# A change to a kernel

A Trainium2 kernel in raw Bass. Each change is traced through the code before it is run; then its result is given, and at the end why.

## The inputs

From the reference program:

~~~python
D_MODEL = 1024
BATCH = 1
SEQ = 1024
DEPTH = 1
DEC_BATCH = 8
DEC_SEQ = 16
PAST_LEN = 256
CHUNK = 64
HEAD_DIM = 64
ATTN_SCALE = HEAD_DIM ** -0.5
NEG_INF = -1e30
EPS = 1e-6
A_HEADS = 8
A_WIDTH = A_HEADS * HEAD_DIM
A_BACK_CHUNKS = 8
A_PAST = A_BACK_CHUNKS * CHUNK
A_BAND = (A_BACK_CHUNKS + 1) * CHUNK
REL_CLIP = 256
REL_SIZE = (CHUNK - 1) + REL_CLIP + 1
B_HEADS = 8
B_KV_HEADS = 2
B_GROUP = B_HEADS // B_KV_HEADS
B_WIDTH = B_HEADS * HEAD_DIM
B_KV_WIDTH = B_KV_HEADS * HEAD_DIM
B_WINDOW = 128
B_BACK_CHUNKS = B_WINDOW // CHUNK
B_PAST = B_BACK_CHUNKS * CHUNK
B_BAND = (B_BACK_CHUNKS + 1) * CHUNK
MIX_WIDTH = A_WIDTH + B_WIDTH
IN_WIDTH = 3 * A_WIDTH + B_WIDTH + 2 * B_KV_WIDTH
PEER_HEADS = 8
N_KEYS = 128
N_EXPERTS = N_KEYS * N_KEYS
PEER_TOPK = 16
D_KEY = 256
D_HALF = D_KEY // 2
PEER_BLOCK = 128
kernel_name = "hymba_chunk_band_swa_peer_stream_step"
_drawn_inputs = setup_inputs
def setup_inputs(seed: int = 0) -> dict:
    key = jax.random.key(seed)
    ks = jax.random.split(key, 20)
    f32 = jnp.float32
    la = min(A_PAST, PAST_LEN)
    lb = min(B_WINDOW, PAST_LEN)
    def nrm(k, shape, scale):
        return jax.random.normal(k, shape, f32) * scale
    return {
        "x_prompt": nrm(ks[0], (BATCH, SEQ, D_MODEL), 1.0),
        "x_sample": nrm(ks[1], (DEC_BATCH, DEC_SEQ, D_MODEL), 1.0),
        "cache_a_k": nrm(ks[2], (DEPTH, DEC_BATCH, la, A_HEADS, HEAD_DIM), 1.0),
        "cache_a_v": nrm(ks[3], (DEPTH, DEC_BATCH, la, A_HEADS, HEAD_DIM), 1.0),
        "cache_b_k": nrm(ks[4], (DEPTH, DEC_BATCH, lb, B_KV_HEADS, HEAD_DIM), 1.0),
        "cache_b_v": nrm(ks[5], (DEPTH, DEC_BATCH, lb, B_KV_HEADS, HEAD_DIM), 1.0),
        "norm1_g": 1.0 + nrm(ks[6], (DEPTH, D_MODEL), 0.02),
        "w_in": nrm(ks[7], (DEPTH, D_MODEL, IN_WIDTH), D_MODEL ** -0.5),
        "rel_bias": nrm(ks[8], (DEPTH, A_HEADS, REL_SIZE), 0.1),
        "sinks": nrm(ks[9], (DEPTH, B_HEADS), 0.5),
        "out_norm_a_g": 1.0 + nrm(ks[10], (DEPTH, A_WIDTH), 0.02),
        "out_norm_b_g": 1.0 + nrm(ks[11], (DEPTH, B_WIDTH), 0.02),
        "w_out": nrm(ks[12], (DEPTH, MIX_WIDTH, D_MODEL), MIX_WIDTH ** -0.5),
        "norm2_g": 1.0 + nrm(ks[13], (DEPTH, D_MODEL), 0.02),
        "w_query": nrm(ks[14], (DEPTH, D_MODEL, PEER_HEADS * D_KEY), D_MODEL ** -0.5),
        "sub_keys": nrm(ks[15], (DEPTH, PEER_HEADS, 2, N_KEYS, D_HALF), D_HALF ** -0.5),
        "expert_u": nrm(ks[16], (DEPTH, N_EXPERTS, D_MODEL), D_MODEL ** -0.5),
        "expert_v": nrm(ks[17], (DEPTH, N_EXPERTS, D_MODEL), PEER_HEADS ** -0.5),
        "norm_f_g": 1.0 + nrm(ks[18], (D_MODEL,), 0.02),
    }
def setup_inputs(seed=0):
    import zlib
    import numpy as np
    out = dict(_drawn_inputs(seed))
    spreads = {}
    factors = {'out_norm_a_g': 9.629, 'out_norm_b_g': 9.61, 'norm2_g': 8.95, 'norm_f_g': 8.414}
    for name, (base, spread) in spreads.items():
        noise = np.random.default_rng([zlib.crc32(name.encode()), seed]).standard_normal(out[name].shape)
        drawn = base * np.exp(spread * noise) if base else spread * noise
        out[name] = __import__('jax').numpy.asarray(drawn.astype(out[name].dtype))
    for name, factor in factors.items():
        out[name] = (out[name] * factor).astype(out[name].dtype)
    return out
~~~

## The kernel

This version passes the check below. Parts that the changes do not touch are left out, as marked.

~~~python
import concourse.bass as bass
from concourse import mybir
from concourse.alu_op_type import AluOpType as ALU
from contextlib import ExitStack
F32 = mybir.dt.float32
U32 = mybir.dt.uint32
BF16 = mybir.dt.bfloat16
ACT = mybir.ActivationFunctionType
AX_X = mybir.AxisListType.X
P = 128
D = 1024
KD = D // P
HD = 64
H = 8
AW = H * HD
NT_PROMPT = 8
NT = 9
W_IN = 3 * AW + AW + 4 * HD
A_BLK = 5
A_KEYS = A_BLK * P
B_KEYS = 2 * P
STREAMS = 8
FR = 16
CA = 256
CB = 128
EPS = 1e-6
SCALE = HD ** -0.5
NEG = -1e30
LOWEST = -3.0e38
NKEYS = 128
TOPK = 16
ROWS = [TOPK // (i + 1) for i in range(TOPK)]
CAND = sum(ROWS)
SLOTS = H * TOPK
RING = 10
FIRST_BLOCK = 4
QSP = 2
FOURS = SLOTS // 4
COLLECT_AT, SQUARES_AT, FINISH_AT = 0, 4, 5
STEP_LENGTH = {"halves": 4, "sums": 6, "best": 3, "experts": 6}
SELECTION = []
# ... lines 42 to 78 stand in the diff
slot, spent = 0, 0
for s in SELECTION:
    while slot < 7 and spent >= FIRST_SHARE[slot]:
        slot, spent = slot + 1, 0
    FIRST_AT[slot][spent >= FIRST_LEAD[slot]].append(s)
    spent += STEP_LENGTH[s[0]]
ARENA = 56000
V_RING, VB_RING = 6, 3
Z_IN = 3 * AW + P
BLOCKS = (0, 1, 3, 4, 2)
PIECES = range(5)
FILL = ((2, 4), (2, 4), (4, 2), (2, 4), (2, 2), (2, 2), (2, 2), (2, 2))
FILL_SAMPLE = ((2, 6), (2, 6), (2, 6), (2, 6), (2, 6), (0, 0), (0, 0), (0, 0))
def fill(t, m, behind):
    counts = FILL if t + 1 < NT_PROMPT else FILL_SAMPLE
    first = sum(sum(c) for c in counts[:m]) + (counts[m][0] if behind else 0)
    return [(i // KD, i % KD) for i in range(first, first + counts[m][behind])]
def ends(t, m, behind):
    return [k for k, j in fill(t, m, behind) if j == KD - 1]
OUT_ORDER = ((1, 0, 2), (1, 1, 3), (0, 0, 6), (0, 1, 7))
OUT_ORDER_SAMPLE = ((1, 0, 0), (1, 1, 1), (0, 0, 6), (0, 1, 7))
S_A, S_B = slice(0, CA + FR), slice(CA + 2 * FR, CA + 3 * FR + CB)
S_KEYS = S_B.stop
class Chain:
    def __init__(self, eng, sem):
# ... lines 104 to 108 left out
    def mark(self, ins):
        ins.then_inc(self.sem, 1)
        self.n += 1
# ... lines 112 to 117 left out
def invert_rms(dve, ch, r, squares, tmp, width):
    v, q = tmp[:, 0, :], tmp[:, 1, :]
    ch.mark(dve.tensor_scalar(v, squares, 1.0 / width, EPS, ALU.mult, ALU.add))
    ch.mark(dve.reciprocal(r, r))
    ch.settle()
    ch.mark(dve.tensor_tensor(q, r, r, ALU.mult))
    ch.settle()
    ch.mark(dve.tensor_tensor(q, q, v, ALU.mult))
    ch.settle()
    ch.mark(dve.tensor_scalar(q, q, -0.5, 1.5, ALU.mult, ALU.add))
    ch.settle()
    ch.mark(dve.tensor_tensor(r, r, q, ALU.mult))
    ch.settle()
def build(nc, ins, outs):
# ... lines 132 to 134 left out
    h_dram = nc.dram_tensor("h_scratch", (NT * P, D), F32, kind="Internal").ap()
    ctx = ExitStack()
    with ctx:
        def sem(name):
            return ctx.enter_context(nc.semaphore(name))
        PS = ctx.enter_context(nc.psum_tensor("PS", [P, 8, 512], F32))
        ident_t = ctx.enter_context(nc.sbuf_tensor("ident", [P, P], F32))
        ident = ident_t[:, :]
# ... lines 143 to 163 left out
        w_out_sb = carve(KD, D)
# ... lines 165 to 185 left out
        x_2 = carve(D)
# ... lines 187 to 208 left out
        x_sb = [carve(D), carve(D), x_2]
# ... lines 210 to 217 left out
        Q_FIRST, K_FIRST = 2, 3
# ... lines 219 to 286 left out
        uv = [arena_t[:, RING_AT + 2 * D * ((r + FIRST_BLOCK) % RING):][:, 0:2 * D] for r in range(RING)]
        assert STATE_AT == RING_AT + 2 * D * RING
        def carve_parts():
            return [carve(D // 2).bitcast(BF16) for _ in range(3)]
        top[0] = STATE_AT
        hb_1, hb_2 = carve(D), carve(D)
        parts_1 = carve_parts()
        top[0] += D // 2
        gf_bc = carve(D)
        expert_T1 = carve(SLOTS).bitcast(U32)
        gate_T1 = carve(SLOTS)
        a_dot = [carve(4) for _ in range(2)]
        a_gelu = [carve(4) for _ in range(2)]
        wz = [carve(4, 63) for _ in range(2)]
        assert top[0] <= ROWS_AT, (top[0], ROWS_AT)
        top[0] = ROWS_AT
        hb_0 = carve(D)
        s_sb = carve(8, P)
        x2 = carve(D)
        qT2 = carve(2 * QSP, P)
        s_left = carve(P)
        g2_bc = carve(D)
        x2T = carve(KD, P)
        x2T_flat = x2T.rearrange("p a b -> p (a b)")
        parts_0 = carve_parts()
        rank = carve(CAND)
        shared = carve(TOPK * CAND + 2 * H * CAND)
# ... lines 314 to 320 stand in the diff
        c_left = s_left[:, 0:CAND]
        fv = carve(H, TOPK)
        fi_u = carve(H, TOPK).bitcast(U32)
        fi = carve(H, TOPK)
        eidx = carve(SLOTS)
        gate = carve(SLOTS)
        expert_T = [carve(SLOTS).bitcast(U32), expert_T1]
        gate_T = [carve(SLOTS), gate_T1]
        gden = carve(H)
        pick = carve(P // 2).bitcast(BF16)
        ss2 = carve(2)
        rstd2 = carve(2)
        newton2 = carve(2, 1)
        hb = [hb_0, hb_1, hb_2]
        parts = [parts_0, parts_1]
        ACC, Q_BANK, K_BANK = 0, 6, 7
        g2_in = sem("g2_in")
        gf_in = sem("gf_in")
        h_in = [sem(f"h_in{p}") for p in range(3)]
        rank_ready = sem("rank_ready")
        zeros_ready = sem("zeros_ready")
        pick_ready = sem("pick_ready")
        ss2_ready = sem("ss2_ready")
        rms2_ready = sem("rms2_ready")
        x2_ready = sem("x2_ready")
        split_ready = sem("split_ready")
        x2T_psum = sem("x2T_psum")
# ... lines 348 to 351 left out
        key_ready = sem("key_ready")
# ... lines 353 to 357 left out
        turn_psum = sem("turn_psum")
        gate_T_ready = sem("gate_T_ready")
        routed = sem("routed")
# ... lines 361 to 374 left out
        with nc.Block() as block:
            @block.sync
            def _(sp):
# ... lines 378 to 428 left out
                for t in range(NT_PROMPT):
                    if t >= 4:
                        store_kv(t)
                    if t >= 1:
                        store_h(t - 1)
                        if t + 2 < NT:
                            rows = x_prompt[(t + 2) * P:(t + 3) * P, :] if t + 2 < NT_PROMPT else x_sample
                            sp.dma_start(x_sb[(t + 2) % 3], rows).then_inc(x_in[(t + 2) % 3], 16)
                    if t + 2 < NT:
# ... lines 438 to 444 left out
                sp.wait_ge(proj_psum, 5 * NT)
                sp.dma_start(g2_bc, g2[0:1, :].broadcast_to([P, D])).then_inc(g2_in, 16)
# ... lines 447 to 472 left out
                sp.dma_start(gf_bc, gf[0:1, :].broadcast_to([P, D])).then_inc(gf_in, 16)
                for t in range(NT):
                    if t >= 1:
                        store(t - 1)
                        if t + 2 < NT:
# ... lines 478 to 480 left out
                store(NT - 1)
                sp.wait_ge(y_stored, 16 * NT)
            @block.gpsimd
            def _(pool):
                ch = Chain(pool, pool_chain)
                ch.mark(pool.memset(ident, 0.0))
# ... lines 487 to 489 left out
                pool.affine_select(out=ident, in_=ident, compare_op=ALU.not_equal, fill=1.0, base=0,
# ... lines 491 to 507 left out
                for t in range(1, NT):
# ... lines 509 to 514 left out
                ch.mark(pool.memset(pick, 0.0))
                ch.settle()
                for i, z in enumerate(wz):
# ... lines 518 to 522 left out
                for t in range(NT):
                    pool.wait_ge(routed, t + 1)
                    for o in range(SLOTS):
# ... lines 526 to 528 left out
                        if n == 0:
                            pool.wait_ge(do_psum, STREAMS)
                            pool.wait_ge(ssq_psum, NT)
                        if n == RING - FIRST_BLOCK:
                            pool.wait_ge(wo_psum, 4 * NT)
                        if n >= RING and (n - RING) % 4 == 0:
                            pool.wait_ge(four_used, (n - RING) // 4 + 1)
                        pool.indirect_dma_start(
                            out=uv[r], out_offset=None, in_=experts,
                            in_offset=bass.IndirectOffsetOnAxis(ap=expert_T[t % 2][:, tok:tok + 1], axis=0))\
                            .then_inc(uv_in[r], 16)
            @block.scalar
            def _(act):
                def norm(t):
# ... lines 543 to 547 left out
                    act.activation(rstd[:, 0:1], ss[:, 0:1], ACT.Sqrt, bias=eps, scale=1.0 / D).then_inc(rms_ready, 1)
                def piece(t, k):
# ... lines 550 to 559 left out
                    elif c == 4:
                        act.activation(vb_ring[t % VB_RING], PS[:, UNIT, P:2 * P], ACT.Copy, scale=scale)
                        act.activation(z[:, 3 * AW:Z_IN], PS[:, UNIT, 0:P], ACT.Copy, scale=scale).then_inc(z_ready, 1)
                    else:
                        at = {0: 0, 1: AW, 3: 2 * AW}[c]
                        act.activation(z[:, at:at + AW], PS[:, UNIT, :], ACT.Copy, scale=scale).then_inc(z_ready, 1)
                def queries(t):
                    for i, (bank, half) in enumerate(((0, 0), (PT, 1))):
# ... lines 568 to 604 left out
                def stream(b):
                    for r in range(2):
                        s = sc_s[2 * (b % 2) + r]
                        for g, cols in enumerate((S_A, S_B)):
# ... lines 609 to 622 left out
                def stream_normalise(b):
                    q = b % 2
                    act.wait_ge(drcp_ready, b + 1)
                    for r in range(2):
                        for g, cols in enumerate((S_A, S_B)):
                            w, c = sc_s[2 * q + r][:, cols], 4 * q + 2 * g + r
                            act.activation(w, w, ACT.Copy, scale=rcp[:, c:c + 1]).then_inc(dp_ready, 1)
                def route(t, step, k=0):
                    p = t % 2
                    queries_in, keys_in = (Q_FIRST, K_FIRST) if t == 0 else (Q_BANK, K_BANK)
                    if step == "norm":
                        act.wait_ge(h_in[t % 3], 16 * (t // 3) + 16)
                        act.activation(x2 if t else x2T_flat, hb[t % 3], ACT.Square, accum_out=ss2[:, 0:1]).then_inc(ss2_ready, 1)
                        act.wait_ge(ss2_ready, t + 1)
                        act.activation(rstd2[:, 0:1], ss2[:, 0:1], ACT.Sqrt, bias=eps, scale=1.0 / D)\
                           .then_inc(rms2_ready, 1)
                    if step == "x2T":
                        act.wait_ge(x2T_psum, t + 1)
                        act.copy(x2T_flat, flat(PT if t == 0 else Q_BANK)).then_inc(x2T_ready, 1)
                    if step == "q":
                        act.wait_ge(q_psum, 4 * t + k + 1)
                        act.copy(qT2.rearrange("p a b -> p (a b)"), PS[:, queries_in, :]).then_inc(q_ready, 1)
                    if step == "keys":
                        act.wait_ge(key_psum, 4 * t + k + 1)
                        if t == 0 and k == 0:
                            act.wait_ge(h_stored, 16 * NT_PROMPT)
                        if 4 * t + k >= 2:
                            act.wait_ge(halves_done, 4 * t + k - 1)
                        at = 4 * (k % 2)
                        act.copy(s_sb[:, at:at + 4, :].rearrange("p a b -> p (a b)"), PS[:, keys_in, :])\
                           .then_inc(key_ready, 1)
                    if step == "gates":
                        act.wait_ge(g_shift, t + 1)
                        act.activation(gate, gate, ACT.Exp).then_inc(g_exp, 1)
                    if step == "turned":
                        act.wait_ge(turn_psum, 2 * t + 2)
                        act.copy(gate_T[p], PS[:, keys_in, 0:P]).then_inc(gate_T_ready, 1)
                        act.wait_ge(gate_T_ready, t + 1)
                def squares(t):
                    act.wait_ge(acc_free, t + 1)
                    act.wait_ge(split_ready, 3 * min(t + 3, NT))
                    act.wait_ge(x2T_psum, min(t + 3, NT))
                    act.activation(x2, hb[t % 3], ACT.Square, accum_out=ss2[:, 1:2]).then_inc(ssf_ready, 1)
                    act.wait_ge(ssf_ready, t + 1)
                    act.activation(rstd2[:, 1:2], ss2[:, 1:2], ACT.Sqrt, bias=eps, scale=1.0 / D)\
                       .then_inc(rmsf_ready, 1)
                act.wait_ge(ident_ready, 2)
                norm(0)
# ... lines 671 to 673 left out
                norm(1)
                for t in range(NT_PROMPT):
# ... lines 676 to 690 left out
                    if t + 1 == NT_PROMPT:
                        route(0, "norm")
                    out_rms(t)
                    if t + 2 < NT:
                        norm(t + 2)
                route(0, "x2T")
                stream(0)
                stream_normalise(0)
                route(0, "q", 0)
                for b in range(STREAMS):
                    if b + 1 < STREAMS:
                        stream(b + 1)
                    stream_turned(b)
                    if b < 4:
                        route(0, "keys", b)
                    if b + 1 < STREAMS:
                        stream_normalise(b + 1)
                    if b < 3:
                        route(0, "q", b + 1)
                output(NT_PROMPT, 0, OA)
                output(NT_PROMPT, 1, OB_SAMPLE)
                route(0, "gates")
                out_rms(NT_PROMPT)
                route(0, "turned")
# ... lines 715 to 729 stand in the diff
                        if n >= 2:
                            act.wait_ge(four_used, n - 1)
                        for g in range(4):
                            tok = 32 * g + f
                            act.activation(wz[n % 2][:, g, 31:32], a_gelu[n % 2][:, g:g + 1], ACT.Copy,
                                           scale=gate_T[t % 2][:, tok:tok + 1]).then_inc(wgt_ready, 1)
                squares(NT - 1)
            @block.vector
            def _(dve):
                ch = Chain(dve, dve_chain)
                def norm(t):
                    dve.wait_ge(rms_ready, t + 1)
                    if t:
                        dve.wait_ge(z_ready, 5 * t)
                    invert_rms(dve, ch, rstd[:, 0:1], ss[:, 0:1], newton[:, :, 0:1], D)
                    dve.sem_inc(rstd_ready, 1)
                def keys(t):
                    slot = slice(t * P, (t + 1) * P)
                    k_to = k_all[:, :, slot] if t < NT_PROMPT else k_new
                    dve.wait_ge(qkT_psum, 4 * t + 2)
                    dve.tensor_copy(k_to, PS[:, 1, :].rearrange("p (a b) -> p a b", a=4)).then_inc(kT_ready, 1)
                    dve.wait_ge(qkT_psum, 4 * t + 4)
                    dve.tensor_copy(kb_all[:, slot] if t < NT_PROMPT else kb_new, PS[:, SSQ, 0:P]).then_inc(kT_ready, 1)
                def out_rms(t):
# ... lines 754 to 788 left out
                def normalise(t, m):
                    w, pair = width(t, m), slice(2 * m, 2 * m + 2)
                    dve.wait_ge(e_ready, 2 * (8 * t + m) + 2)
                    if m >= 4:
                        dve.wait_ge(es_ready, 4 * t + m - 3)
                        ch.mark(dve.tensor_tensor(den[:, pair], den[:, pair], es[:, 2 * m - 8:2 * m - 6], ALU.add))
                        ch.settle()
                    ch.mark(dve.reciprocal(rcp[:, pair], den[:, pair]))
# ... lines 797 to 800 left out
                def stream(b):
# ... lines 802 to 805 left out
                    for r in range(2):
                        for g, (cols, floor) in enumerate(((S_A, LOWEST), (S_B, sink_sb[:, H + r:H + r + 1]))):
# ... lines 808 to 816 left out
                def stream_reciprocals(b):
# ... lines 818 to 820 left out
                    ch.mark(dve.tensor_tensor(den[:, 4 * q + 2:4 * q + 4], den[:, 4 * q + 2:4 * q + 4], es[:, 2 * q:2 * q + 2],
# ... lines 822 to 824 left out
                def dot(t, o):
# ... lines 826 to 829 left out
                    if n >= 8 and n % 4 == 0:
                        dve.wait_ge(gelu_ready, n // 4 - 1)
                    dve.tensor_tensor_reduce(uv[r][:, 0:D], uv[r][:, 0:D], xb(n), 1.0, 0.0, ALU.mult, ALU.add,
                                             a_dot[(n // 4) % 2][:, n % 4:n % 4 + 1]).then_inc(dots_ready, 1)
                def top16(values, left, src, idx):
                    ch.mark(dve.max(values[:, 0:8], src))
                    ch.settle()
                    ch.mark(dve.match_replace(left, values[:, 0:8], src, LOWEST))
                    ch.mark(dve.max_index(idx[:, 0:8], values[:, 0:8], src))
                    ch.settle()
                    ch.mark(dve.max(values[:, 8:16], left))
                    ch.settle()
                    ch.mark(dve.max_index(idx[:, 8:16], values[:, 8:16], left))
                def route(t, step, k=0, h=0):
                    p = t % 2
                    hs = slice(QSP * k, QSP * (k + 1))
                    if step == "norm":
                        if t == 0:
                            dve.wait_ge(g2_in, 16)
                            dve.wait_ge(qkT_psum, 4 * NT)
                            dve.wait_ge(kv_stored, 16 * 14)
                        dve.wait_ge(rms2_ready, t + 1)
                        invert_rms(dve, ch, rstd2[:, 0:1], ss2[:, 0:1], newton2, D)
                        dve.scalar_tensor_tensor(out=x2, in0=hb[t % 3], scalar=rstd2[:, 0:1], in1=g2_bc,
# ... lines 854 to 867 stand in the diff
                            dve.wait_ge(key_ready, 4 * t + k + 1)
                            ch.pass_on()
                        top16(sv[:, l, :], s_left, s_sb[:, 4 * (k % 2) + h, :], si_u[:, l, :])
                        ch.settle()
                        if h == 3:
                            dve.sem_inc(halves_done, 1)
                    if step == "sums":
                        ch.mark(dve.tensor_copy(si[:, 4 * k:4 * k + 4, :], si_u[:, 4 * k:4 * k + 4, :]))
                        ch.settle()
                        si4 = si.rearrange("p (h two) k -> p h two k", two=2)
                        sv4 = sv.rearrange("p (h two) k -> p h two k", two=2)
                        ch.mark(dve.tensor_scalar(si4[:, hs, 0, :], si4[:, hs, 0, :], float(NKEYS), None, ALU.mult))
                        ch.settle()
                        at = 0
                        for i, w in enumerate(ROWS):
                            if w == 1 and i and ROWS[i - 1] == 1:
                                continue
                            m = ROWS.count(1) if w == 1 else 1
                            for dst, v4 in ((cand, sv4), (expert_of, si4)):
                                if w == 1:
                                    a = v4[:, hs, 0, i:i + m]
                                    b = v4[:, hs, 1, 0:1].broadcast_to([P, QSP, m])
                                else:
                                    a = v4[:, hs, 0, i:i + 1].broadcast_to([P, QSP, w])
                                    b = v4[:, hs, 1, 0:w]
                                ch.mark(dve.tensor_tensor(dst[:, hs, at:at + w * m], a, b, ALU.add))
                            at += w * m
                        assert at == CAND
                        ch.settle()
                    if step == "best":
# ... lines 898 to 900 left out
                    if step == "experts":
                        l = QSP * k + h
                        ch.mark(dve.tensor_copy(fi[:, l, :], fi_u[:, l, :]))
                        ch.settle()
                        ch.mark(dve.tensor_tensor(onehot, rank.unsqueeze(1).broadcast_to([P, TOPK, CAND]),
                                                  fi[:, l, :].unsqueeze(2).broadcast_to([P, TOPK, CAND]), ALU.is_equal))
                        ch.settle()
                        ch.mark(dve.tensor_tensor(onehot, onehot,
                                                  expert_of[:, l, :].unsqueeze(1).broadcast_to([P, TOPK, CAND]), ALU.mult))
                        ch.settle()
                        dve.tensor_reduce(eidx[:, TOPK * l:TOPK * (l + 1)], onehot, AX_X, ALU.add)\
                           .then_inc(eidx_ready, 1)
                        dve.wait_ge(eidx_ready, H * t + l + 1)
                    if step == "shift":
                        dve.tensor_tensor(gate.rearrange("p (h k) -> p h k", h=H), fv,
                                          fv[:, :, 0:1].broadcast_to([P, H, TOPK]), ALU.subtract).then_inc(g_shift, 1)
                    if step == "gates":
                        g3 = gate.rearrange("p (h k) -> p h k", h=H)
                        dve.wait_ge(g_exp, t + 1)
                        ch.mark(dve.tensor_reduce(gden, g3, AX_X, ALU.add))
                        ch.settle()
                        ch.mark(dve.reciprocal(gden, gden))
                        ch.settle()
                        dve.tensor_tensor(g3, g3, gden.unsqueeze(2).broadcast_to([P, H, TOPK]), ALU.mult)\
                           .then_inc(gate_ready, 1)
# ... lines 926 to 932 stand in the diff
                       .then_inc(acc_free, 1)
                def finish(t):
                    dve.wait_ge(rmsf_ready, t + 1)
                    if t == 0:
                        dve.wait_ge(gf_in, 16)
                    invert_rms(dve, ch, rstd2[:, 1:2], ss2[:, 1:2], newton2, D)
                    ch.restart()
                    dve.scalar_tensor_tensor(out=hb[t % 3], in0=hb[t % 3], scalar=rstd2[:, 1:2], in1=gf_bc,
                                             op0=ALU.mult, op1=ALU.mult).then_inc(y_ready, 1)
                norm(0)
                keys(0)
                norm(1)
                dve.wait_ge(const_in, 16 * 5)
                dve.wait_ge(masks, 4)
                for t in range(NT_PROMPT):
                    if t:
                        residual(t - 1, 2)
                    reduce(t, 0)
                    if t:
                        residual(t - 1, 3)
                    for m in range(8):
                        normalise(t, m)
                        if m < 7:
                            reduce(t, m + 1)
# ... lines 957 to 961 left out
                    keys(t + 1)
                    out_rms(t)
                    if t + 1 == NT_PROMPT:
                        route(0, "norm")
                    residual(t, 0)
                    residual(t, 1)
                    if t + 2 < NT:
                        norm(t + 2)
# ... lines 970 to 975 left out
                route(0, "split_high")
                route(0, "split_low")
                dve.wait_ge(rank_ready, 1)
                for b in range(STREAMS):
                    if b + 1 < STREAMS:
                        stream(b + 1)
                    for step, *k in FIRST_AT[b][0]:
                        route(0, step, *k)
                    if b + 1 < STREAMS:
                        stream_reciprocals(b + 1)
                    for step, *k in FIRST_AT[b][1]:
                        route(0, step, *k)
                route(0, "shift")
                out_rms(NT_PROMPT)
                route(0, "turned")
                route(0, "gates")
                for i in range(4):
                    residual(NT_PROMPT, i)
                for t in range(NT):
                    for f in range(FOURS):
                        n = t * FOURS + f
                        for i in range(4):
                            dot(t, 4 * f + i)
                            if t and f == COLLECT_AT and i == 1:
# ... lines 1000 to 1011 stand in the diff
            def _(pe):
                def tr(bank, k, src):
                    return pe.transpose(PS[:, bank, k * P:(k + 1) * P], src, ident)
                def project(t, k, j):
                    c = BLOCKS[k]
                    if t == 0:
                        if j % 4 == 0:
                            pe.wait_ge(w_in_in[c][j // 4], 16)
                    if j == 0:
                        if k:
                            pe.wait_ge(z_ready, 5 * t + k)
                        else:
                            pe.wait_ge(xT_ready, t + 1)
                            if t >= 2:
                                pe.wait_ge(h_ready, 4 * (t - 1))
                                pe.wait_ge(z_ready, 5 * t)
                    w = min(512, W_IN - 512 * c)
                    mm = pe.matmul(PS[:, UNIT, 0:w], xT[:, j, :], w_in_sb[:, j, 512 * c:512 * c + w],
                                   start=(j == 0), stop=(j == KD - 1))
                    if j == KD - 1:
                        mm.then_inc(proj_psum, 1)
                def turn_qk(t):
                    pe.wait_ge(z_ready, 5 * t + 4)
                    if t:
# ... lines 1036 to 1052 left out
                def scores(t, m):
# ... lines 1054 to 1062 left out
                    for at in range(0, w, 4 * P):
                        n = min(w - at, 4 * P)
                        for h in range(2):
                            rows = slice(64 * h, 64 * h + 64)
                            keys = k_all[rows, m, k0 + at:k0 + at + n] if m < 4 else kb_all[rows, k0:k0 + n]
                            bank = 2 * h + at // (4 * P) if m < 4 else h
                            mm = pe.matmul(PS[:, bank, 0:n], qT[rows, m * P:(m + 1) * P], keys, start=True, stop=True)
# ... lines 1070 to 1139 left out
                def stream_turn(b):
# ... lines 1141 to 1144 left out
                    for r in range(2):
                        pe.wait_ge(dp_ready, 4 * b + 2 * r + 2)
                        s = sc_s[2 * (b % 2) + r]
                        for i, c0 in enumerate((0, P, CA + 3 * FR)):
                            tr(PT + r, i, s[:, c0:c0 + P])
                        pe.transpose(PS[0:48, PT + r, 3 * P:4 * P], s[:, CA:CA + 48], ident).then_inc(dpT_psum, 1)
                def stream_values(b):
# ... lines 1152 to 1156 left out
                    for j in range(4):
                        at = slice(j * P + b * FR, j * P + b * FR + FR)
                        for i in range(3):
                            for r in range(2):
# ... lines 1161 to 1163 left out
                                pe.matmul(PS[64 * r:64 * r + 64, OA, at], v, w, start=(i == 0), stop=(i == 2))
# ... lines 1165 to 1173 left out
                def spread_x(n):
                    t, o = n // SLOTS, n % SLOTS
                    if t >= NT:
                        return
                    if n == 0:
                        pe.wait_ge(routed, 1)
                        pe.wait_ge(gate_T_ready, 1)
                        pe.wait_ge(sso_ready, NT)
                    if o == 0:
                        pe.wait_ge(split_ready, 3 * t + 3)
# ... lines 1184 to 1186 left out
                    for c in range(2):
                        for k in range(3):
                            mm = pe.matmul(PS[:, 2 + 2 * (n % 2) + c, :], pick[:, tok:tok + 1].broadcast_to([P, P]),
                                           parts[t % 2][k][:, 512 * c:512 * c + 512], start=(k == 0), stop=(k == 2))
                    mm.then_inc(xb_ready, 1)
                def weigh_experts(n, c):
                    t, f = n // FOURS, n % FOURS
                    if c == 0:
                        pe.wait_ge(wgt_ready, 4 * n + 4)
                        if f == 0 and t:
                            pe.wait_ge(acc_free, t)
                        if n == 0:
                            pe.wait_ge(h_ready, 4 * NT)
                    for g in range(4):
                        r = (4 * n + g) % RING
                        mm = pe.matmul(PS[32 * g:32 * g + 32, ACC + c, :], wz[n % 2][:, g, 31 - f:63 - f],
                                       uv[r][:, D + 512 * c:D + 512 * c + 512], start=(f == 0), stop=(f == FOURS - 1))
                    if c == 1:
                        mm.then_inc(four_used, 1)
                def route(t, step, k=0, l=0):
                    queries_in, keys_in = (Q_FIRST, K_FIRST) if t == 0 else (Q_BANK, K_BANK)
                    if step == "x2T":
                        pe.wait_ge(x2_ready, t + 1)
                        bank = Q_BANK
                        if t == 0:
                            bank = PT
# ... lines 1213 to 1221 stand in the diff
                    if step == "q":
                        if t == 0 and l == 0:
                            pe.wait_ge(w_query_in[k], 16)
                            if k == 0:
                                pe.wait_ge(h_ready, 4 * NT_PROMPT - 2)
                        if l == 0 and k == 0:
                            pe.wait_ge(x2T_ready, t + 1)
                        if l == 0 and k:
                            pe.wait_ge(q_ready, 4 * t + k)
                        c = (4 * k + l) * P
                        for j in range(KD):
                            mm = pe.matmul(PS[:, queries_in, l * P:(l + 1) * P], w_query_sb[:, j, c:c + P], x2T[:, j, :],
                                           start=(j == 0), stop=(j == KD - 1))
                        if l == 3:
                            mm.then_inc(q_psum, 1)
                    if step == "keys":
                        pe.wait_ge(q_ready, 4 * t + k + 1)
                        if t == 0 and k == 0:
# ... lines 1240 to 1252 stand in the diff
                pe.wait_ge(ident_ready, 2)
                for k in PIECES:
                    for j in range(KD):
                        project(0, k, j)
                turn_qk(0)
                scores(0, 0)
                for t in range(NT_PROMPT):
                    for m in range(8):
                        if m < 7:
                            scores(t, m + 1)
                        for k, j in fill(t, m, 0):
                            project(t + 1, k, j)
                        if m:
                            weigh(t, m - 1)
                        turn(t, m)
                        for k, j in fill(t, m, 1):
                            project(t + 1, k, j)
                        if has_own(t, m):
                            turn_own(t, m)
                    weigh(t, 7)
                    pe.wait_ge(masks, 4)
                    turn_qk(t + 1)
                    for i in range(3):
                        out_project(t, i)
                        if t + 1 == NT_PROMPT and i == 1:
                            route(0, "x2T")
# ... lines 1279 to 1283 left out
                for l in range(4):
                    route(0, "q", 0, l)
                for b in range(STREAMS):
# ... lines 1287 to 1289 left out
                        stream_values(b - 1)
                    stream_turn(b)
                    if b < 4:
                        route(0, "keys", b)
                    if b < 3:
                        for l in range(4):
                            route(0, "q", b + 1, l)
                stream_values(STREAMS - 1)
                out_squares(NT_PROMPT)
                out_project(NT_PROMPT, 0)
                route(0, "turn_experts")
                out_project(NT_PROMPT, 1)
                out_project(NT_PROMPT, 2)
                out_project(NT_PROMPT, 3)
                route(0, "turn_gates")
                pe.wait_ge(pick_ready, 1)
                spread_x(0)
                spread_x(1)
                for t in range(NT):
                    for f in range(FOURS):
                        n = t * FOURS + f
                        spread_x(4 * n + 2)
                        spread_x(4 * n + 3)
                        spread_x(4 * n + 4)
# ... lines 1314 to 1325 stand in the diff
    import concourse.bacc as bacc
    from concourse import mybir as mb
    from concourse.bass_utils import run_bass_kernel_spmd as run
    def turned_b(a):
        return a.reshape(2, 4, 64, *a.shape[1:]).swapaxes(0, 1).reshape(a.shape)
    rel = np.asarray(rel_bias)[0]
    dist = 512 + np.arange(128)[:, None] - np.arange(640)[None, :]
    bias_a = rel[:, np.clip(dist, -63, 256) + 63].transpose(1, 0, 2)
    slope = 2.0 ** -np.arange(1, 9, dtype=np.float32)
    q, c = np.arange(128)[:, None], np.arange(256)[None, :]
    outside = (c // 64 < q // 64) | (c // 64 > q // 64 + 2)
    bias_b = np.where(outside[:, None, :], np.float32(-1e30),
                      -slope[None, :, None] * np.abs(128 + q - c).astype(np.float32)[:, None, :]).astype(np.float32)
    frame = np.arange(16)[:, None]
    rel_s = rel[:, np.clip(256 + frame - np.arange(272)[None, :], -63, 256) + 63]
    alibi_s = -slope[:, None, None] * np.abs(128 + frame - np.arange(144)[None, :]).astype(np.float32)[None]
    bias_s = np.zeros((4, 32, 2, 432), np.float32)
    sink_rows = np.zeros((4, 32, 2), np.float32)
    for j in range(4):
        for r in range(2):
            bias_s[j, :16, r, 0:272] = rel_s[2 * j + r]
            bias_s[j, :16, r, 288:304] = alibi_s[4 * r + j][:, 128:144]
            bias_s[j, :16, r, 304:432] = alibi_s[4 * r + j][:, 0:128]
            sink_rows[j, :16, r] = np.asarray(sinks)[0, 4 * r + j]
# ... lines 1350 to 1377 left out
    for name, a in arrays.items():
        a = np.ascontiguousarray(a)
        sent[f"in_{name}"] = a
        ins.append(nc.dram_tensor(f"in_{name}", a.shape, mb.dt.from_np(a.dtype), kind="ExternalInput").ap())
    shapes = [(1024, 1024), (128, 1024), (512, 512), (512, 512), (128, 128), (128, 128),
              (128, 512), (128, 512), (128, 128), (128, 128)]
    outs = [nc.dram_tensor(f"out_{i}", s, mb.dt.float32, kind="ExternalOutput").ap() for i, s in enumerate(shapes)]
# ... lines 1385 to 1388 left out
    return tuple(np.asarray(r[f"out_{i}"]).reshape(s) for i, s in enumerate(final))
~~~

## The check

Each version is built for the chip and then run in the instruction-level simulator with its race detector on. The run must end, and the outputs must be finite and agree with the reference within bounds. A version can fail by a data race, a semaphore race, a deadlock, NaN or inf, wrong values, a read of memory that it has not written, or a refusal by the build. The simulator fills memory that was never written with NaN and refuses most reads of bytes that still belong to an earlier tile.

## Change 1, to the kernel above

~~~diff
--- before.py
+++ after.py
@@ -42,37 +42,40 @@
 for k in range(4):
     SELECTION += [("halves", k, l) for l in range(4)]
     SELECTION += [("sums", k), ("best", k, 0), ("experts", k, 0), ("best", k, 1), ("experts", k, 1)]
-def schedule(q_at, select_at, select_fours):
-    pe, act, dve = {}, {}, {}
-    for i, at in enumerate(q_at):
-        pe.setdefault(at, []).append(("q", i // 4, i % 4))
+PE_AT, ACT_AT, DVE_AT = {}, {}, {}
+def at(table, four, t, *step):
+    table.setdefault(four, []).append((t, *step))
+def schedule(t, norm, x2T, q_at, select, select_fours, last):
+    zero = (t - 1) * FOURS
+    at(ACT_AT, zero + norm, t, "norm")
+    at(DVE_AT, zero + norm, t, "norm")
+    at(PE_AT, zero + x2T, t, "x2T")
+    at(ACT_AT, zero + x2T + 1, t, "x2T")
+    high, low = (1, 1) if t == 1 else (0, 1)
+    at(DVE_AT, zero + high, t, "split_high")
+    at(DVE_AT, zero + low, t, "split_low")
+    for i, four in enumerate(q_at):
+        at(PE_AT, zero + four, t, "q", i // 4, i % 4)
         if i % 4 == 3:
-            pe.setdefault(at + 1, []).append(("keys", i // 4))
-            act.setdefault(at + 1, []).append(("q", i // 4))
-            act.setdefault(at + 2, []).append(("keys", i // 4))
+            wait = 2 if t > 2 and i == 3 else 0
+            at(ACT_AT, zero + four + 1, t, "q", i // 4)
+            at(PE_AT, zero + four + 1 + wait, t, "keys", i // 4)
+            at(ACT_AT, zero + four + 2 + wait, t, "keys", i // 4)
     length, spent = sum(STEP_LENGTH[s[0]] for s in SELECTION), 0
     for s in SELECTION:
-        dve.setdefault(select_at + spent * select_fours // length, []).append(s)
+        at(DVE_AT, zero + select + spent * select_fours // length, t, *s)
         spent += STEP_LENGTH[s[0]]
-    last = select_at + select_fours
-    dve[last - 1].append(("shift",))
-    act.setdefault(last, []).append(("gates",))
-    dve[last] = [("gates",)]
-    pe.setdefault(last + 1, []).extend([("turn_experts",), ("turn_gates",)])
-    act.setdefault(last + 2, []).append(("turned",))
-    dve[last + 2] = [("turned",)]
-    return pe, act, dve
-PE_AT, ACT_AT, DVE_AT = {}, {}, {}
-PE_AT[False], ACT_AT[False], DVE_AT[False] = schedule([-1] + [f for f in range(19) if f % 5 != 3], 4, 21)
-del PE_AT[False][-1]
-DVE_AT[False][0], DVE_AT[False][1] = [("split_high",)], [("split_low",)]
-PE_AT[True], ACT_AT[True], DVE_AT[True] = schedule([2 + 5 * (i // 4) + i % 4 // 2 for i in range(16)], 5, 21)
-PE_AT[True][1] = [("x2T",)]
-ACT_AT[True][0], ACT_AT[True][2] = [("norm",)], [("x2T",)]
-DVE_AT[True][0], DVE_AT[True][1] = [("norm",)], [("split_high",), ("split_low",)]
-PE_EARLY = {30: [("x2T",)], 31: [("q", 0, 0)]}
-ACT_EARLY = {29: [("norm",)], 31: [("x2T",)]}
-DVE_EARLY = {29: [("norm",)]}
+    at(DVE_AT, zero + last, t, "shift")
+    at(ACT_AT, zero + last + 1, t, "gates")
+    at(DVE_AT, zero + last + 1, t, "gates")
+    at(PE_AT, zero + last + 2, t, "turn_experts")
+    at(PE_AT, zero + last + 2, t, "turn_gates")
+    at(ACT_AT, zero + last + 3, t, "turned")
+    at(DVE_AT, zero + last + 3, t, "turned")
+schedule(1, 0, 1, [2 + 5 * (i // 4) + i % 4 // 2 for i in range(16)], 5, 21, 25)
+schedule(2, -3, -2, [-1] + [f for f in range(19) if f % 5 != 3], 4, 21, 24)
+for t in range(3, NT):
+    schedule(t, -13, -11, [four + l for four in (-10, -2, 4, 11) for l in range(4)], -3, 29, 25)
 FIRST_SHARE = (20, 26, 26, 10, 10, 10, 10, 48)
 FIRST_LEAD = (0, 6, 6, 6, 6, 6, 6, 0)
 FIRST_AT = {b: ([], []) for b in range(8)}
@@ -314,7 +317,6 @@
         onehot = shared[:, 0:TOPK * CAND].rearrange("p (a b) -> p a b", b=CAND)
         cand = shared[:, TOPK * CAND:(TOPK + H) * CAND].rearrange("p (a b) -> p a b", b=CAND)
         expert_of = shared[:, (TOPK + H) * CAND:].rearrange("p (a b) -> p a b", b=CAND)
-        left = shared[:, 0:D]
         sv = carve(16, TOPK)
         si_u = carve(16, TOPK).bitcast(U32)
         si = carve(16, TOPK)
@@ -715,15 +717,11 @@
                 act.wait_ge(zeros_ready, 2)
                 for t in range(NT):
                     for f in range(FOURS):
-                        if t + 1 < NT:
-                            for step, *k in ACT_AT[t == 0].get(f, ()):
-                                route(t + 1, step, *k)
-                        if t + 2 < NT:
-                            for step, *k in ACT_EARLY.get(f, ()):
-                                route(t + 2, step, *k)
+                        n = t * FOURS + f
+                        for step in ACT_AT.get(n, ()):
+                            route(*step)
                         if t and f == SQUARES_AT:
                             squares(t - 1)
-                        n = t * FOURS + f
                         act.wait_ge(dots_ready, 4 * n + 4)
                         act.activation(a_gelu[n % 2], a_dot[n % 2], ACT.Gelu).then_inc(gelu_ready, 1)
                         act.wait_ge(gelu_ready, n + 1)
@@ -854,14 +852,15 @@
                                                  op0=ALU.mult, op1=ALU.mult).then_inc(x2_ready, 1)
                     if step == "split_high":
                         dve.wait_ge(x2_ready, t + 1)
+                        dve.wait_ge(x2T_psum, t + 1)
                         dve.tensor_copy(parts[p][0], x2).then_inc(split_ready, 1)
                         dve.wait_ge(split_ready, 3 * t + 1)
-                        ch.mark(dve.tensor_tensor(left, x2, parts[p][0], ALU.subtract))
+                        ch.mark(dve.tensor_tensor(x2, x2, parts[p][0], ALU.subtract))
                     if step == "split_low":
                         ch.settle()
-                        dve.tensor_copy(parts[p][1], left).then_inc(split_ready, 1)
+                        dve.tensor_copy(parts[p][1], x2).then_inc(split_ready, 1)
                         dve.wait_ge(split_ready, 3 * t + 2)
-                        dve.tensor_tensor(parts[p][2], left, parts[p][1], ALU.subtract).then_inc(split_ready, 1)
+                        dve.tensor_tensor(parts[p][2], x2, parts[p][1], ALU.subtract).then_inc(split_ready, 1)
                     if step == "halves":
                         l = 4 * k + h
                         if h == 0:
@@ -926,7 +925,9 @@
                         ch.restart()
                     if step == "turned":
                         dve.wait_ge(turn_psum, 2 * t + 1)
-                        dve.tensor_copy(expert_T[p], PS[:, Q_FIRST if t == 0 else Q_BANK, 0:P]).then_inc(routed, 1)
+                        if t:
+                            dve.wait_ge(gate_T_ready, t + 1)
+                        dve.tensor_copy(expert_T[p], PS[:, K_BANK, P:2 * P] if t else PS[:, Q_FIRST, 0:P]).then_inc(routed, 1)
                 def collect(t):
                     dve.wait_ge(four_used, FOURS * (t + 1))
                     dve.tensor_tensor(hb[t % 3], PS[:, ACC:ACC + 2, :].rearrange("p a b -> p (a b)"), hb[t % 3], ALU.add)\
@@ -1000,12 +1001,8 @@
                                 collect(t - 1)
                             if t and f == FINISH_AT and i == 0:
                                 finish(t - 1)
-                        if t + 1 < NT:
-                            for step, *k in DVE_AT[t == 0].get(f, ()):
-                                route(t + 1, step, *k)
-                        if t + 2 < NT:
-                            for step, *k in DVE_EARLY.get(f, ()):
-                                route(t + 2, step, *k)
+                        for step in DVE_AT.get(n, ()):
+                            route(*step)
                 collect(NT - 1)
                 finish(NT - 1)
             @block.tensor
@@ -1213,9 +1210,11 @@
                             pe.wait_ge(qT_ready, 2 * NT)
                             pe.wait_ge(kT_ready, 2 * NT)
                             pe.wait_ge(sso_ready, NT_PROMPT)
-                        if t:
+                        elif t < 3:
                             pe.wait_ge(routed, t)
                             pe.wait_ge(gate_T_ready, t)
+                        else:
+                            pe.wait_ge(key_ready, 4 * t)
                         for j in range(KD):
                             mm = tr(bank + j // 4, j % 4, x2[:, j * P:(j + 1) * P])
                         mm.then_inc(x2T_psum, 1)
@@ -1240,13 +1239,16 @@
                             pe.wait_ge(subk_in, 16)
                         if k:
                             pe.wait_ge(key_ready, 4 * t + k)
+                        elif t >= 3:
+                            pe.wait_ge(routed, t)
+                            pe.wait_ge(gate_T_ready, t)
                         for l in range(4):
                             mm = pe.matmul(PS[:, keys_in, l * P:(l + 1) * P], qT2[:, l, :], subk_sb[:, 4 * k + l, :],
                                            start=True, stop=True)
                         mm.then_inc(key_psum, 1)
                     if step == "turn_experts":
                         pe.wait_ge(eidx_ready, H * t + H)
-                        pe.transpose(PS[:, queries_in, 0:P], eidx, ident).then_inc(turn_psum, 1)
+                        pe.transpose(PS[:, K_BANK, P:2 * P] if t else PS[:, Q_FIRST, 0:P], eidx, ident).then_inc(turn_psum, 1)
                     if step == "turn_gates":
                         pe.wait_ge(gate_ready, t + 1)
                         pe.transpose(PS[:, keys_in, 0:P], gate, ident).then_inc(turn_psum, 1)
@@ -1314,12 +1316,8 @@
                         spread_x(4 * n + 5)
                         weigh_experts(n, 0)
                         weigh_experts(n, 1)
-                        if t + 1 < NT:
-                            for step, *k in PE_AT[t == 0].get(f, ()):
-                                route(t + 1, step, *k)
-                        if t + 2 < NT:
-                            for step, *k in PE_EARLY.get(f, ()):
-                                route(t + 2, step, *k)
+                        for step in PE_AT.get(n, ()):
+                            route(*step)
 def kernel(x_prompt, x_sample, cache_a_k, cache_a_v, cache_b_k, cache_b_v, norm1_g, w_in, rel_bias, sinks,
            out_norm_a_g, out_norm_b_g, w_out, norm2_g, w_query, sub_keys, expert_u, expert_v, norm_f_g):
     import numpy as np
~~~

### Trace

1. Hunks in order.
- H1: the per-tile and `*_EARLY` tables become `PE_AT/ACT_AT/DVE_AT` keyed by global four n, with `zero = 32(t-1)`. Tiles 3 to 8 get a new, earlier schedule.
- H2: `left` (alias of `shared[:, 0:D]`) is removed.
- H3: the ACT loop reads `ACT_AT[n]`.
- H4: the DVE split works in place in `x2`, behind a new wait `x2T_psum >= t+1`.
- H5: DVE "turned" for t>0 waits on `gate_T_ready` and reads bank 7, columns 128:256.
- H6: the DVE loop reads `DVE_AT[n]`.
- H7: PE "x2T" for t>=3 waits on `key_ready >= 4t` in place of `routed` and `gate_T_ready`.
- H8: PE "keys" k=0 for t>=3 takes those two waits; `turn_experts` writes bank 7, columns 128:256.
- H9: the PE loop reads `PE_AT[n]`.

2. Tables by hand. Tiles 1 and 2 keep their old positions: tile 2 norm at n=29, x2T at 30 (ACT 31), first q at 31. For t>=3, relative to zero, with the previous tile's frame in brackets:
- norm -13 (19), PE x2T -11 (21), ACT x2T -10 (22).
- PE q0 at -10..-7, ACT q0 -6, PE keys0 -4 (28), ACT keys0 -3 (29).
- q1 -2..1, keys1 PE 2, ACT 3; q2 4..7, keys2 8, 9; q3 11..14, keys3 15, 16.
- The selection length is 4·(16+6+18)=160, at -3+spent·29//160: halves begin at -3, 4, 11, 18; the last experts step is at -3+27=24.
- shift 25, gates 26, turns 27, turned 28; split 0 and 1.
The module-level function `at` is shadowed only by locals inside other functions, so the build is unaffected.

3. `hb` and `h_in` at the earlier norm. Tile 3 norm runs at n=51 and waits `h_in[0] >= 32`. That load follows `store(0)`, which follows `finish(0)` at n=37. Tile 8 norm at n=211 needs store(5), finished at n=197. The load is reachable in time.

4. Writers of `x2`: DVE norm(T) and ACT norm(T) (`act.activation(x2 if t else x2T_flat, ...)`), the split of T, and `squares`. ACT norm(T) at frame 19 of tile T-1 must follow split(T-1), done by DVE at frames 0 and 1, which now also writes `x2`. ACT runs `squares(T-3)` at frame 4, which waits `split_ready >= 3·min(T,9)`, the last increment of split(T-1). For T=2 (n=29) no `squares` has run; ACT four 28 waits `dots_ready`, and those dots follow split(1) at n=1 on DVE, with `halves_done` and `g_shift` waits between. Closed.

5. `squares(t)` runs at n=32(t+1)+4 and overwrites `x2`. It waits for split(t+2), run at 32(t+1)+0 and +1, and for `x2T_psum >= t+3`. Norm(t+3) comes at 32(t+1)+19, after it on ACT, and DVE norm waits `rms2_ready`. So `x2` of tile T lives from frame -13 to +1 with no `squares` inside. `ss2`/`rstd2` columns 0 and 1 stay apart; `newton2` is DVE only.

6. In-place split. Does `x2 = x2 - parts[0]` hit PE's transposes of `x2`? The new `dve.wait_ge(x2T_psum, t + 1)` closes it; the increment sits on the last transpose, and matmuls complete in order, as the Trainium skill's page "TensorE: Matmul & The Clock Gate" states. Same-engine reads are guarded by the `split_ready` waits and `ch.settle()`. Tile 1: PE x2T at n=1 waits `routed >= 1`, already met before the loop; DVE split at n=1 follows. PE four 1 needs DVE dots up to 7 only. No cycle. The arithmetic is unchanged.

7. PE x2T(T), T>=3, writes banks 6 and 7 (`bank + j // 4`, j to 7) at frame 21 of tile T-1. The last reader of bank 7 is ACT keys3(T-1), whose increment brings `key_ready` to 4(T-1)+4=4T, the new wait. The last reader of bank 6 is ACT q3(T-1), awaited by PE keys3. The earlier turned(T-2) reads were awaited by PE keys0(T-1), or by x2T(2) for T=3. For T=3 (n=53), tile 2's ACT keys3 is at 32+20=52, earlier. `x2T_flat` is rewritten after PE q3(T-1), since ACT waits `x2T_psum`.

8. New order on bank 7: x2T(T) at frame 21, ACT copy of banks 6–7 at 22, turns of tile T-1 at 27 (for T=3, tile 2 turns at n=58, ACT x2T(3) at 54). Is the transpose `turn_experts(T-1)` into bank 7 ordered after ACT's x2T read? PE q0(T), l=0, at frame 22 waits `x2T_ready >= T+1`, before the turns. Closed. ACT q0(T) at 26 reads bank 6 while turns write bank 7: different banks.

9. Two transposes into bank 7, columns 128:256 then 0:128. The second clears bits, not data, per the Trainium skill's page "PSUM — Partial Sum Buffer", so both results survive. That page also makes ACT and DVE reads of one bank collide: ACT waits `turn_psum >= 2t+2`, DVE now waits `gate_T_ready >= t+1`, so write, ACT read and DVE read are serial. Before the turns, keys3(T) was read by ACT: halves k=3 wait `key_ready`, and `eidx_ready` follows. Tiles 1 and 2: x2T(2) at n=30 still waits `routed`, after turns at 27; tile 2's x2T read precedes its keys.

10. PE keys0(T) at frame 28 overwrites bank 7 after waiting `routed >= T` and `gate_T_ready >= T`. ACT turned and DVE turned at frame 28 produce them. Deadlock question: DVE four 28 dots need `spread_x` from PE four 27; ACT route at 28 comes before its gelu and needs PE turns at 27; PE four 28 `weigh_experts` needs ACT four 28. All point backward. DVE halves at 29 waits for ACT keys0 at 29, which waits for PE keys0 at 28 and `halves_done >= 4T-1`. ACT route at 29 precedes gelu 29 and needs no dot of 29. No cycle.

11. `qT2`: ACT q1(T) at 2 overwrites after `q_psum`, and PE q1 at -2..1 follows keys0 at -4 in PE order. PE q1 l=0 waits `q_ready >= 4T+1` before rewriting bank 6. ACT q0(T) follows keys3(T-1) likewise. PE keys k waits `key_ready >= 4T+k`.

12. Selection state shared by tiles T-1 and T. Halves(T) start at 29, after shift (25), gates (26), turned (28). `eidx` of T is first written at spent 25, frame 1, after DVE turned(T-1) waited on `turn_psum`. Waits: keys k ACT at -3, 3, 9, 16 precede halves at -3, 4, 11, 18; ACT keys2 at 9 needs halves1... `halves_done >= 4T+1` is halves0, done by frame -1; keys3 needs halves1, done at 6. Gates: DVE 26 waits `g_exp` from ACT 26, which waits `g_shift` from DVE 25. PE turns at 27 wait DVE 26. `expert_T[p]`, `gate_T[p]` and `parts[p]` are written at most one four later than before, and `routed` still precedes the gathers at frame 32.

13. The bodies of `Chain.restart` and `pass_on` are left out. The printed lines put the `ch.restart()` of "gates" and of `finish` on DVE only. Split_high at 0 leaves a mark, settled at 1 at the latest.

14. Weighing. No fault was found. The riskiest new access is PE keys0(T) and the turns sharing bank 7 with x2T(T); `pe.wait_ge(x2T_ready, t + 1)`, `pe.wait_ge(key_ready, 4 * t)` and the `routed`/`gate_T_ready` waits close it. The version is expected to pass.

Verdict before the run: it passes the check (chance of passing: 80 in 100).

### Result

The version passed the check. It also gave the right result on a Trainium2 chip.

## Why change 1 passed

A near version failed with a data race:

~~~text
PsumBankConflict: PSUM bank conflict (core 0): DVE READ(PS) and the earlier Activation READ(PS) both use PSUM bank 7, partitions 0-31, and nothing orders them: the earlier instruction is Activation instruction #709 and engine DVE is only synchronized with Activation instructions through #708.
Prior Instruction I-5566 : ACT TensorCopy wait:S[turn_psum]>=4 out=[dt.float32@arena_set+44160:[[56000, 128], [1, 128]]] in=[dt.float32@PS_set+3584:[[4096, 128], [1, 128]]]  update:S[gate_T_ready]++1
Current Instruction I-10620 : DVE TensorCopy wait:S[turn_psum]>=4 out=[dt.uint32@arena_set+44032:[[56000, 128], [1, 128]]] in=[dt.float32@PS_set+3712:[[4096, 128], [1, 128]]]  update:S[routed]++1
~~~

From that version to this one:

~~~diff
--- before.py
+++ after.py
@@ -925,5 +925,7 @@
                         ch.restart()
                     if step == "turned":
-                        dve.wait_ge(turn_psum, 2 * t + (2 if t else 1))
+                        dve.wait_ge(turn_psum, 2 * t + 1)
+                        if t:
+                            dve.wait_ge(gate_T_ready, t + 1)
                         dve.tensor_copy(expert_T[p], PS[:, K_BANK, P:2 * P] if t else PS[:, Q_FIRST, 0:P]).then_inc(routed, 1)
                 def collect(t):
~~~

Bank 7 is the place most at risk. Before the change `turn_experts` wrote `queries_in` (bank 6 for t>0) and `turn_gates` wrote bank 7, so the DVE and ACT "turned" copies read different banks. The change puts both results in `K_BANK`, at columns 128:256 and 0:128. The Trainium skill's page "PSUM — Partial Sum Buffer" states the deciding rule: two engines on one bank × quadrant collide, read against read included, even at disjoint columns, and colliding readers mostly get wrong data. The message applies the same rule.

The line that keeps it right is `dve.wait_ge(gate_T_ready, t + 1)`. ACT's copy waits `turn_psum >= 2t+2` and increments `gate_T_ready`, so both transposes, the ACT read and the DVE read run in series.

The near version waited only `turn_psum >= 2t+2` on DVE. That orders DVE after both transposes but not after ACT. The message names this pair for t=1: I-5566 (ACT, offset 3584 = 7·512) and I-10620 (DVE, offset 3712 = 3584+128), both waiting `turn_psum>=4`.

The next write to bank 7, PE x2T for t=2 and PE keys k=0 for t>=3, waits on `routed` and `gate_T_ready`. A version without those two waits was not run.

The trace in hindsight. Step 9 decided it: it named the ACT and DVE read collision on bank 7 and closed it with `gate_T_ready >= t+1`. Step 14 named another risk on bank 7, PE keys0 and the turns against x2T, and did not single out the DVE wait.

Step 7 is false in "tile 2's ACT keys3 is at 32+20=52". The list `f % 5 != 3` over `range(19)` drops 18, so the last q is at 17, PE keys3 at 18 and ACT keys3 at 19, which is n=51. That still precedes x2T(3) at n=53, so the conclusion stands.

Step 10 is wrong in "DVE four 28 dots need `spread_x` from PE four 27". PE four n issues `spread_x(4 * n + 2)` to `spread_x(4 * n + 5)`, so four 27 covers only dots 112 and 113 of four 28, and dots 114 and 115 come from PE four 28. Those calls stand before the `route` steps of that four, so there is still no cycle.

Step 3 rested on the left-out `hb` load lines, and step 13 on the left-out `Chain.restart` and `pass_on`. The passing run settles both for the check.

To carry over. When a change moves two results into one PSUM bank × quadrant and different engines read them, check that one reader is ordered after the other, as here by a wait on the other reader's completion semaphore. A shared wait on the producer and disjoint columns do not keep the two reads apart.
